# A change to a kernel

A Trainium2 kernel in raw Bass. Each change is traced through the code before it is run; then its result is given, and at the end why.

## The inputs

From the reference program:

~~~python
D_MODEL = 1024
BATCH = 1
SEQ = 256
DEPTH = 1
CHUNK = 64
Q_BLOCK = 128
SB_HEADS = 8
SB_HEAD_DIM = D_MODEL // SB_HEADS
SB_WIDTH = SB_HEADS * SB_HEAD_DIM
RET_HEADS = 4
RET_KEY_DIM = D_MODEL // RET_HEADS
RET_VAL_DIM = D_MODEL // RET_HEADS
RET_QK_WIDTH = RET_HEADS * RET_KEY_DIM
RET_WIDTH = RET_HEADS * RET_VAL_DIM
ROPE_BASE = 10000.0
EPS = 1e-6
SPLIT_SIZES = (SB_WIDTH, SB_WIDTH, SB_WIDTH, SB_WIDTH,
               RET_QK_WIDTH, RET_QK_WIDTH, RET_WIDTH, RET_WIDTH,
               D_MODEL, D_MODEL)
IN_COLS = sum(SPLIT_SIZES)
SPLIT_POINTS = tuple(int(v) for v in np.cumsum(SPLIT_SIZES)[:-1])
MLA_HEADS = 8
QK_NOPE = 64
QK_ROPE = 32
QK_HEAD = QK_NOPE + QK_ROPE
V_HEAD = 64
Q_LORA = 256
KV_LORA = 128
ROPE_THETA = 10000.0
RWKV_HEADS = 8
RWKV_HEAD = 64
RWKV_DIM = RWKV_HEADS * RWKV_HEAD
DECAY_LORA = 64
AAA_LORA = 64
GATE_LORA = 128
GN_EPS = 64e-5
PEER_HEADS = 8
N_KEYS = 128
N_EXPERTS = N_KEYS * N_KEYS
D_KEY = 256
HALF_KEY = D_KEY // 2
TOPK = 16
def setup_inputs(seed=0):
    out = dict(first_inputs(seed))
    for name, value in second_inputs(seed + 1).items():
        if name != "x":
            out[name + "_2"] = value
    return out
def setup_inputs(seed=0):
    import zlib
    import numpy as np
    out = dict(_drawn_inputs(seed))
    spreads = {}
    factors = {'b_merge': 8.0,
     'sb_q_gain': 8.0,
     'sb_k_gain': 8.0,
     'ret_out_gain': 3.529,
     'norm_mix_2': 5.083,
     'q_a_norm_2': 64.0,
     'w_uq_2': 17.644,
     'kv_a_norm_2': 64.0,
     'q_norm_2': 64.0,
     'k_norm_2': 64.0,
     'w_decay_up_2': 64.0,
     'w_aaa_up_2': 3.545,
     'aaa_base_2': 5.002,
     'k_k_2': 64.0,
     'k_a_2': 7.525,
     'r_k_2': 4.091,
     'ln_x_w_2': 64.0,
     'ln_x_b_2': 200.0,
     'norm_ffn_2': 39.168,
     'w_ukv_2': 5.022,
     'w_o_mla_2': 4.987,
     'decay_base_2': 8.0,
     'w_query_2': 8.0,
     'sub_keys1_2': 8.0,
     'sub_keys2_2': 8.0,
     'expert_down_2': 8.0,
     'expert_up_2': 8.0}
    for name, (base, spread) in spreads.items():
        noise = np.random.default_rng([zlib.crc32(name.encode()), seed]).standard_normal(out[name].shape)
        drawn = base * np.exp(spread * noise) if base else spread * noise
        out[name] = __import__('jax').numpy.asarray(drawn.astype(out[name].dtype))
    for name, factor in factors.items():
        out[name] = (out[name] * factor).astype(out[name].dtype)
    return out
~~~

## The kernel

This version passes the check below. Parts that the changes do not touch are left out, as marked.

~~~python
from contextlib import ExitStack, contextmanager
import numpy as np
import concourse.bass as bass
from concourse import mybir
from concourse.alu_op_type import AluOpType as ALU
F32 = mybir.dt.float32
I32 = mybir.dt.int32
U32 = mybir.dt.uint32
F32R = mybir.dt.float32r
ACT = mybir.ActivationFunctionType
AX = mybir.AxisListType.X
P = 128
S = 256
TT = S // P
D = 1024
KT = D // P
CW = 512
# ... lines 18 to 20 left out
MLA_H, NOPE, ROPE, VH, QH = 8, 64, 32, 64, 96
Q_LORA, KV_LORA = 256, 128
RH, RN = 8, 64
RD = RH * RN
# ... lines 25 to 27 left out
NEG = -1e30
# ... lines 29 to 40 left out
class Queue:
    name = "queue"
    def __init__(self, eng, sem):
        self.eng, self.sem, self.count = eng, sem, 0
        self.i, self.per, self.seen = None, 0, {}
    def after(self, *marks):
        for m in marks:
            if m.i is None:
                if self.seen.get(id(m.sem), 0) >= m.base:
                    continue
                if self.i is None:
                    self.seen[id(m.sem)] = m.base
            assert m.base > 0
            self.eng.wait_ge(m.sem, m.value())
        return self.eng
    def mark(self, instruction):
        instruction.then_inc(self.sem, 1)
        self.count += 1
        return self.now()
    def now(self):
        return Mark(self.sem, self.count, self.i, self.per)
class Count:
# ... lines 63 to 65 left out
    def mark(self, instruction):
        instruction.then_inc(self.sem, self.step)
        self.count += self.step
        return self.now()
    def now(self, back=0):
        assert self.count >= back * self.step
        return Mark(self.sem, self.count - back * self.step, self.i, self.per)
# ... lines 73 to 87 left out
def constants():
# ... lines 89 to 91 left out
    c = {"ident": np.eye(P), "negtri": -(s >= t).astype(np.float32), "negones": -np.ones((P, P)),
         "lt": lt, "ltbias": np.concatenate([(1 - lt) * NEG, np.zeros((P, P)), (1 - lt) * NEG], 1)}
    tok = np.arange(S, dtype=np.float32)[:, None]
# ... lines 95 to 98 left out
    full = np.arange(S)
# ... lines 100 to 117 left out
    causal = np.where(t <= s, 0.0, NEG)
    c["causal"] = np.concatenate([causal, np.zeros((P, P)), causal], 1)
    c["iota"] = np.broadcast_to(t * 1.0, (P, P))
    inv = np.float32(10000.0) ** (-np.arange(ROPE // 2, dtype=np.float32) / np.float32(ROPE // 2))
    c["invf"] = np.broadcast_to(inv[None, :], (P, ROPE // 2))
    second = {k: np.asarray(v, np.float32) for k, v in c.items()}
    return first, second
def pack(tables):
    at, where = 0, {}
    for k, v in tables.items():
        where[k] = (at, v.shape[1])
        at += v.shape[1]
# ... lines 130 to 133 left out
def program(nc, ctx, I, out):
# ... lines 135 to 147 left out
    block_done = arrivals("block_done", 1)
    taken = [arrivals("taken_dve", 1), arrivals("taken_act", 1)]
    start_in, first_in, merge_in = arrivals("start_in"), arrivals("first_in"), arrivals("merge_in")
    second_in, third_in = arrivals("second_in"), arrivals("third_in")
    NP = 6
# ... lines 153 to 161 left out
    cursor = [(nc.sbuf_base + 63) // 64 * 64]
    def carve(name, *shape, dt=F32):
        n = int(np.prod(shape)) * 4
        t = nc.alloc_sbuf_tensor_at(name, [P, *shape], dt, offset=cursor[0])
        cursor[0] += (n + 31) // 32 * 32
        assert cursor[0] <= nc.sbuf_usable_end, (name, cursor[0])
        return t.ap()
    bank = [ctx.enter_context(nc.psum_tensor(f"bank{b}", [P, CW], F32)).ap() for b in range(8)]
    def fence():
        marks = [q.now() for q in everyone]
        for q in everyone:
            q.after(*marks)
        return marks
    ident = carve("ident", P)
    hT_at = cursor[0]
    hT = carve("hT", KT, S)
    slot_at = cursor[0]
    slot = [carve(f"slot{j}", KT * CW) for j in range(2)]
    stat = carve("stat", 192)
    col = carve("col", 3)
    cT, cs = carve("cT", KT), carve("cs", KT)
    gain1 = carve("gain1", KT)
    modT = carve("modT", 8, KT)
    lasting_top = cursor[0]
    X = carve("X", TT, D)
    gt = carve("gt", D)
    persistent_top = cursor[0]
    def load(dst, src, count, q=sp):
        return count.mark(q.eng.dma_start(dst, src, allow_slow_non_contiguous=True))
# ... lines 191 to 195 left out
    load(ident, table("ident"), start_in)
# ... lines 197 to 199 left out
    def slot_view(j, k, n):
        return slot[j][:, 0:k * n].rearrange("p (k n) -> p k n", k=k)
    def load_chunk(src, c, i=None):
# ... lines 203 to 205 left out
        slot_in[j].mark(sp.eng.dma_start(slot_view(j, src.shape[1], src.shape[2]), src))
    def used(blocks):
        blocks_behind.append(blocks + (blocks_behind[-1] if len(blocks_behind) > 2 else 0))
    def stream(W, starts_widths, blocks=2):
        for a, n in starts_widths:
            c = len(blocks_behind) - 2
            load_chunk(W[:, a:a + n].rearrange("(k p) n -> p k n", p=P), c)
            used(blocks)
    def stream_loop(W, c0, pairs):
        c = len(blocks_behind) - 2
        with engine_loop(nc, pairs, (sp,), {slot_in[0]: 16, slot_in[1]: 16}) as (i, _):
            for j in range(2):
                load_chunk(W[:, bass.ds(i * 2 * CW + c0 + j * CW, CW)].rearrange("(k p) n -> p k n", p=P), c + j, i)
        for _ in range(2 * pairs):
            used(2)
    w_in, w_in2 = I["w_in"][0], I["w_in_2"][0]
    MLA_IN = Q_LORA + KV_LORA + ROPE
    GATES = MLA_IN + 3 * RD + 64 + 64 + 128
    stream(w_in, [(0, CW), (CW, CW)])
# ... lines 225 to 233 stand in the diff
    stream(I["w_query_2"][0], [(CW * j, CW) for j in range(4)])
    for c in slot_in:
        c.count = 0
    for k, v in enumerate((1.0, EPS, GN_EPS)):
        col_ready = dve.mark(dve.eng.memset(col[:, k:k + 1], v))
    for _ in range(2):
        taken[0].mark(dve.after(dve.now()).memset(stat[:, 190:191], 0.0))
        dve.after(taken[0].now())
        taken[1].mark(act.after(col_ready).copy(stat[:, 191:192], col[:, 0:1]))
        act.after(taken[1].now())
    next_slot, next_bank = [0], [0]
    def next_chunk():
        j = next_slot[0]
        next_slot[0] = 1 - j
        slot_in[j].count += 16
        return j, slot_in[j].now()
    def open_block(t, arrived):
        b = next_bank[0]
        next_bank[0] = (b + 1) % 4
        pe.after(arrived, taken[t].now(1))
        return bank[b]
    def token_block(lhs, w, t, arrived):
        sums = open_block(t, arrived)[:, 0:w.shape[2]]
        for k in range(w.shape[1]):
            mm = pe.eng.matmul(sums, lhsT=lhs[:, k, t * P:(t + 1) * P], rhs=w[:, k, :],
                               start=(k == 0), stop=(k == w.shape[1] - 1))
        return sums, block_done.mark(mm)
    def project(lhs, kn, n, take, parts=1, before=None):
        j, arrived = next_chunk()
        w = slot_view(j, kn, n * parts)
        for part in range(parts):
            for t in range(TT):
# ... lines 266 to 271 stand in the diff
        return taken[1].mark(act.after(done).copy(dst, sums))
    def rstd(dst, sums, n, eps_col, *after):
        m = act.mark(act.after(*after).activation(dst, sums, ACT.Sqrt, bias=col[:, eps_col:eps_col + 1],
                                                  scale=1.0 / n))
        return dve.mark(dve.after(m).reciprocal(dst, dst))
    bank_read = {b: [] for b in range(4, 8)}
    def transposes(dst, tiles, ready, scale=None, bias=None, size=4):
        marks = []
        for g in range(0, len(tiles), size):
            b = 4 + (g // size) % 4
            pe.after(*ready, *bank_read[b])
            n = size
            for k in range(n):
                tr = pe.eng.transpose(bank[b][:, k * P:(k + 1) * P], tiles[g + k], ident)
# ... lines 286 to 292 left out
            bank_read[b] = [m]
            if bias is not None:
                m = dve.mark(dve.after(m).tensor_tensor(to, to, bias(g, n), ALU.add))
            marks.append(m)
        return marks
    def features(tmp, gain, bias, *ready):
        for t in range(TT):
            m = act.mark(act.after(*ready).activation(tmp[:, t, :], X[:, t, :], ACT.Square,
                                                      accum_out=stat[:, t:t + 1]))
        r = rstd(stat[:, 2:4], stat[:, 0:2], D, 1, m)
        m = dve.mark(dve.after(r).tensor_tensor(tmp, X, stat[:, 2:4].unsqueeze(2).broadcast_to([P, TT, D]),
                                                ALU.mult))
        tiles = [tmp[:, t, k * P:(k + 1) * P] for t in range(TT) for k in range(KT)]
        def of(v):
            return lambda g, n: v[:, g % KT:g % KT + n].unsqueeze(2).broadcast_to([P, n, P])
        return transposes(lambda g, n: hT[:, g % KT:g % KT + n, (g // KT) * P:(g // KT + 1) * P], tiles, [m],
                          of(gain), of(bias) if bias is not None else None)
    P1 = carve("P1", TT, 10, D)
# ... lines 311 to 323 left out
    work_top = cursor[0]
    h_ready = features(P1[:, :, Q_, :], gain1, None, start_loaded)
    c_ready = act.mark(act.after(start_loaded).activation(cs, cT, ACT.Silu))
    AW, PIECES = 256, ((0, 1), (2,), (3, 4), (5,))
    ada_w = [P1[:, a // 3, RQ + 2 * (a % 3):RQ + 2 * (a % 3) + 2, :].rearrange("p g d -> p (g d)")
             .rearrange("p (k n) -> p k n", k=KT) for a in range(NP)]
# ... lines 330 to 333 left out
    def load_piece(a, i):
        at = i * (NP * AW) + a * AW
        ada_in[a].mark(act.eng.dma_start(ada_w[a], w_ada[:, bass.ds(at, AW)].rearrange("(k p) n -> p k n", p=P)))
        ada_in[a].mark(act.eng.dma_start(ada_b[a][0:1, :], I["b_ada_2"][:, bass.ds(at, AW)]))
# ... lines 338 to 341 left out
    pe.after(*h_ready)
    dve.after(c_ready, *h_ready)
    act.after(*h_ready)
    def turn_a(i, start, load_next):
        piece_done, row_done = {}, {}
        def sum_pieces(b):
            for a in PIECES[b]:
                acc, w = ada_acc[a], ada_w[a]
                m = dve.mark(dve.after(start[ada_in[a]], start[pe]).tensor_scalar(acc, w[:, 0, :], cs[:, 0:1], None, ALU.mult))
                for k in range(1, KT):
# ... lines 352 to 368 left out
        for j in range(2):
            def take(part, t, sums, done):
                take_copy(P1c[:, t, bass.ds(i * (2 * CW) + j * CW, CW)], t, sums, done)
                sum_rows(2 * j + t)
                store_rows(2 * j + t)
            project(hT, KT, CW, take, before=lambda b: sum_pieces(2 * j + b))
    with engine_loop(nc, 3, (pe, dve, act),
                     {pe: 6, dve: 54, block_done: 4, taken[0]: 2, taken[1]: 2, slot_in[0]: 16, slot_in[1]: 16,
                      **{c: 32 for c in ada_in}, **{c: 16 for c in mod_out}}) as (i, start):
        turn_a(i, start, True)
    turn_a(3, {c: c.now() for c in (pe, *ada_in, *mod_out)}, False)
    mod_stored = [c.now() for c in mod_out]
    fenced = fence()
    act.after(taken[0].now(), taken[1].now())
    dve.after(taken[0].now(), taken[1].now())
    sq = P1[:, :, M1:M2 + 1, :]
    sums = stat[:, 0:32].rearrange("p (t g h) -> p t g h", t=TT, g=2)
    for t in range(TT):
        m = act.mark(act.eng.activation(sq[:, t], P1[:, t, Q_:K_ + 1, :], ACT.Square))
        m = dve.mark(dve.after(m).tensor_reduce(sums[:, t], sq[:, t].rearrange("p g (h d) -> p g h d", h=SB_H), AX, ALU.add))
# ... lines 389 to 391 left out
    cursor[0] = work_top
# ... lines 393 to 400 left out
    ret_gain, bmerge = carve("ret_gain", D), carve("bmerge", 2 * D)
# ... lines 402 to 406 left out
    with engine_loop(nc, 4, (pe, dve, act),
                     {pe: 8, dve: 14, act: 8, block_done: 4, taken[0]: 2, taken[1]: 2,
# ... lines 409 to 419 left out
        def turned(j):
            b = bank[4 + j]
            pe.after(n[j])
            for g in range(2):
                for t in range(TT):
                    m = pe.eng.transpose(b[:, (2 * g + t) * P:(2 * g + t + 1) * P], sb_n[j][:, t, g, :], ident)
# ... lines 426 to 462 left out
        for c in range(2):
            project(hT, KT, CW, lambda part, t, sums, done: take_copy(
                P1c[:, t, bass.ds(i * (2 * CW) + RQ * D + c * CW, CW)], t, sums, done),
# ... lines 466 to 468 left out
    fence()
    act.after(*[c.now() for c in taken])
    dve.after(*[c.now() for c in taken])
    m = act.mark(act.eng.activation(P1[:, :, RG, :], P1[:, :, RG, :], ACT.Silu))
    gate_ready = dve.mark(dve.after(m, merge_loaded).tensor_tensor(
        P1[:, :, RG, :], P1[:, :, RG, :], ret_gain.unsqueeze(1).broadcast_to([P, TT, D]), ALU.mult))
# ... lines 475 to 478 left out
    with engine_loop(nc, 2, (pe, dve, act),
                     {pe: 8, dve: 16, act: 4, block_done: 4, taken[0]: 2, taken[1]: 2,
# ... lines 481 to 493 left out
        def turned(j):
            for g in range(2):
                b = bank[4 + 2 * j + g]
                pe.after(n[j])
                for h in range(2):
                    for t in range(TT):
                        m = pe.eng.transpose(b[:, (2 * h + t) * P:(2 * h + t + 1) * P], ret_n[j][:, t, g, h, :], ident)
# ... lines 501 to 526 left out
        for c in range(2):
            project(hT, KT, CW, lambda part, t, sums, done: take_copy(
                P1c[:, t, bass.ds(i * (2 * CW) + M1 * D + c * CW, CW)], t, sums, done),
                before=lambda b: before(2 * c + b))
    fence()
    act.after(*[c.now() for c in taken])
    dve.after(*[c.now() for c in taken])
    cursor[0] = work_top
    oaT, obT = carve("oaT", KT, S), carve("obT", KT, S)
    def tiles_of(x):
        return [x[:, t, k * P:(k + 1) * P] for t in range(TT) for k in range(x.shape[2] // P)]
    def to_features(dst, x, *ready):
        n = x.shape[2] // P
        return transposes(lambda g, c: dst[:, g % n:g % n + c, (g // n) * P:(g // n + 1) * P], tiles_of(x), ready,
                          size=min(n, 4))
    oa_ready = to_features(oaT, P1[:, :, G_, :])
# ... lines 543 to 559 left out
    def take_gated(gate, merged, aside, add, ready):
        def take(c, t, sums, done):
            at = slice(c * CW, (c + 1) * CW)
            to = aside if add else merged
            if t == 0:
                m = taken[0].mark(dve.after(done, ready).tensor_tensor(to[:, t, at], sums, gate(t, at), ALU.mult))
            else:
                m = taken[1].mark(act.after(done).copy(aside[:, t, at], sums))
                m = dve.mark(dve.after(m, ready).tensor_tensor(to[:, t, at], aside[:, t, at], gate(t, at), ALU.mult))
            if add:
                m = dve.mark(dve.after(m).tensor_tensor(merged[:, t, at], merged[:, t, at], aside[:, t, at], ALU.add))
            last["merged"] = m
        return take
    def take_residual(aside, gate=None):
        def take(c, t, sums, done):
            at = slice(c * CW, (c + 1) * CW)
            x, s = X[:, t, at], aside[:, t, at]
            if t == 1:
                done = taken[1].mark(act.after(done).copy(s, sums))
                sums = s
            if gate is None:
                m = dve.after(done).tensor_tensor(x, x, sums, ALU.add)
            else:
                m = dve.after(done).tensor_tensor(s, sums, gate[:, at], ALU.mult)
            m = taken[0].mark(m) if t == 0 else dve.mark(m)
            if gate is not None:
                m = dve.mark(dve.after(m).tensor_tensor(x, x, s, ALU.add))
        return take
    merged, aside = P1[:, :, Q_, :], P1[:, :, K_, :]
    pe.after(*oa_ready)
    for c in range(2):
        take = take_gated(lambda t, at: P1[:, t, M1, at], merged, aside, False, merge_ready)
        project(oaT, KT, CW, lambda part, t, sums, done: take(c, t, sums, done))
    act.after(last["merged"])
    ob_ready = to_features(obT, ret_o, ret_ready)
    pe.after(*ob_ready)
    for c in range(2):
        take = take_gated(lambda t, at: P1[:, t, M2, at], merged, aside, True, merge_ready)
        project(obT, KT, CW, lambda part, t, sums, done: take(c, t, sums, done))
    m_ready = to_features(hT, merged, last["merged"])
    pe.after(*m_ready)
    for c in range(2):
        take = take_residual(aside)
        project(hT, KT, CW, lambda part, t, sums, done: take(c, t, sums, done))
    fence()
    for q in everyone + (sp,):
        q.after(*[c.now() for c in taken])
    act.after(*mod_stored)
    cursor[0] = persistent_top
    P2 = carve("P2", TT, w_in2.shape[1])
    upto, below, shift, carry = (carve(n, P) for n in ("upto", "below", "shift", "carry"))
# ... lines 611 to 617 stand in the diff
    mla_weights = cursor[0]
    w_uq, w_ukv = carve("w_uq", 2, MLA_H * QH), carve("w_ukv", 1, MLA_H * (NOPE + VH))
    lora = carve("lora", RD)
    w_gate = carve("w_gate", RD)
    base_rows = carve("base_rows", 2, RD)
    ones_row = carve("ones_row", P)
    vec = {n: carve(n, RD) for n in ("k_k_2", "k_a_2", "r_k_2", "ln_x_w_2", "ln_x_b_2")}
    mu_at = cursor[0]
    mu = carve("mu", 3 * RD + 256)
    block2_top = cursor[0]
    mods = mod_rows[0:48, :]
# ... lines 629 to 637 stand in the diff
        return (v if len(v.shape) == 1 else v.rearrange("h d -> (h d)")).partition_broadcast(P)
    load(pos, I["positions_2"].rearrange("a (t p) -> p (a t)", p=P), second_in, act)
    for name, ap in (("q_a_norm_2", qa_gain), ("kv_a_norm_2", kva_gain), ("q_norm_2", q_gain), ("k_norm_2", k_gain)):
        load(ap, spread(name), second_in, act)
    load(w_uq, I["w_uq_2"][0].rearrange("(k p) n -> p k n", p=P), second_in, act)
    load(w_ukv, I["w_ukv_2"][0].rearrange("(k p) n -> p k n", p=P), second_in, act)
    load(lora[0:64, :], I["w_decay_up_2"][0], second_in, act)
    load(lora[64:128, :], I["w_aaa_up_2"][0], second_in, act)
    load(w_gate, I["w_gate_up_2"][0], second_in, act)
    load(base_rows[0:1, 0, :], I["decay_base_2"], second_in, act)
    load(base_rows[0:1, 1, :], I["aaa_base_2"], second_in, act)
# ... lines 649 to 678 stand in the diff
    tmp = carve("tmp", TT, MLA_H * P)
    Qm, KVm = carve("Qm", TT, MLA_H * QH), carve("KVm", TT, MLA_H * P)
    qh, kh = carve("qh", TT, MLA_H, QH), carve("kh", TT, MLA_H, QH)
    cs2 = carve("cs2", 4, TT * ROPE // 2)
    ropet = [carve(f"ropet{j}", TT, MLA_H, ROPE // 2) for j in range(2)]
    for t in range(TT):
        for j, (c0, n) in enumerate(((0, Q_LORA), (Q_LORA, KV_LORA), (Q_LORA + KV_LORA, ROPE))):
            m = act.mark(act.eng.activation(tmp[:, t, 0:n], P2[:, t, c0:c0 + n], ACT.Square,
                                            accum_out=stat[:, 48 + 2 * j + t:49 + 2 * j + t]))
            act.after(m)
    for j, n in enumerate((Q_LORA, KV_LORA, ROPE)):
        r = rstd(stat[:, 48 + 2 * j:50 + 2 * j], stat[:, 48 + 2 * j:50 + 2 * j], n, 1, m)
    for t in range(TT):
        for j, (c0, n, g) in enumerate(((0, Q_LORA, qa_gain), (Q_LORA, KV_LORA, kva_gain))):
            m = dve.mark(dve.after(r).scalar_tensor_tensor(lat[:, t, c0:c0 + n], P2[:, t, c0:c0 + n],
# ... lines 694 to 700 stand in the diff
    c3 = two_pi - c1 - c2
    magic = 1.5 * 2.0 ** 23
    angle, turns, cosv, sinv = (cs2[:, k, :] for k in range(4))
    posf = stat[:, 60:62]
    m = dve.mark(dve.eng.tensor_copy(posf, pos))
    m = dve.mark(dve.after(m).tensor_tensor(angle.rearrange("p (t n) -> p t n", t=TT), posf.unsqueeze(2).broadcast_to([P, TT, ROPE // 2]),
                                            invf.unsqueeze(1).broadcast_to([P, TT, ROPE // 2]), ALU.mult))
# ... lines 708 to 712 left out
    m = dve.mark(dve.after(m).tensor_scalar(cosv, angle, np.pi / 2, None, ALU.add))
    m = dve.mark(dve.after(m).tensor_scalar(turns, cosv, np.pi, -two_pi, ALU.is_gt, ALU.mult))
    m = dve.mark(dve.after(m).tensor_tensor(cosv, cosv, turns, ALU.add))
    m = dve.mark(dve.after(m).tensor_scalar(cosv, cosv, pi, -pi, ALU.min, ALU.max))
    m = act.mark(act.after(m).activation(cs2[:, 2, :], cosv, ACT.Sin))
# ... lines 718 to 723 stand in the diff
        for t in range(TT):
            sums, done = token_block(latT, w_uq[:, :, half * n:(half + 1) * n], t, second_loaded)
            take_copy(Qm[:, t, half * n:(half + 1) * n], t, sums, done)
    for half in range(2):
        for t in range(TT):
            sums, done = token_block(latT[:, 2:3, :], w_ukv[:, :, half * CW:(half + 1) * CW], t, second_loaded)
# ... lines 730 to 735 stand in the diff
    m = act.mark(act.after(m).activation(sqQ, Qv, ACT.Square))
    st = [stat[:, 64 + 16 * k:80 + 16 * k] for k in range(3)]
    sv = [x.rearrange("p (t h) -> p t h", t=TT) for x in st]
    dve.after(m)
# ... lines 740 to 744 left out
    for k, n in enumerate((NOPE, ROPE, NOPE)):
# ... lines 746 to 751 left out
    for dst, src, f, g, n, at_ in ((qh, Qv, 0, q_gain[:, 0:NOPE], NOPE, 0), (qh, Qv, 1, q_gain[:, NOPE:], ROPE, NOPE),
# ... lines 753 to 758 left out
    def rope(dst, x, heads):
        R = ROPE // 2
# ... lines 761 to 777 left out
        m = dve.mark(dve.eng.tensor_copy(dst[:, :, :, R:], b))
        dve.after(m)
        return m
    rope_c = carve("rope_c", TT, MLA_H, ROPE // 2)
    rope(qh[:, :, :, NOPE:], qh[:, :, :, NOPE:], MLA_H)
# ... lines 783 to 788 stand in the diff
    mla_w = [carve(f"mla_w{j}", 3 * P) for j in range(4)]
    om = tmp[:, :, 0:MLA_H * VH]
    st4 = stat[:, 112:144].rearrange("p (j n) -> p j n", j=4)
    P2c = P2
    pe.after(heads_ready)
    dve.after(heads_ready)
    with engine_loop(nc, 2, (pe, dve, act),
                     {pe: 16, dve: 40, act: 12, block_done: 4, taken[0]: 2, taken[1]: 2,
                      slot_in[0]: 16, slot_in[1]: 16}) as (i, start):
        ready, tr, sm, wm = {}, {}, {}, {}
        dve.after(start[pe], start[act])
        act.after(start[pe], start[dve])
        def staged(j):
            for t in range(TT):
                for g, x in enumerate((qh, kh)):
                    ready[j] = dve.mark(dve.eng.tensor_copy(mla_i[j][:, t, g, :],
                                                            x[:, t, bass.ds(i * 4 + j, 1), :].rearrange("p a d -> p (a d)")))
        def turned(j):
            b = bank[4 + j]
            pe.after(ready[j])
            for g in range(2):
                for t in range(TT):
                    m = pe.eng.transpose(b[0:QH, (2 * g + t) * P:(2 * g + t + 1) * P], mla_i[j][:, t, g, :], ident)
# ... lines 812 to 814 left out
        def scores(j):
# ... lines 816 to 819 left out
            m = dve.mark(dve.after(m).tensor_tensor(mla_s[j], z[:, 0:3 * P], causal, ALU.add))
# ... lines 821 to 827 left out
        def by_keys(j):
            b = bank[4 + j]
            pe.after(sm[j])
            for k in range(3):
                m = pe.eng.transpose(b[:, k * P:(k + 1) * P], mla_w[j][:, k * P:(k + 1) * P], ident)
# ... lines 833 to 849 left out
        for c in range(2):
            project(hT, KT, CW, lambda part, t, sums, done: take_copy(
                P2[:, t, bass.ds(i * (2 * CW) + (GATES + c * CW), CW)], t, sums, done),
# ... lines 853 to 855 left out
    fence()
    for q in everyone:
        q.after(*[c.now() for c in taken])
    omT = hT.rearrange("p k n -> p (k n)")[:, 0:4 * S].rearrange("p (k n) -> p k n", k=4)
    om_ready = to_features(omT, om)
    for t in range(TT):
        g = P2[:, t, GATES:]
        gates2_ready = act.mark(act.eng.activation(g, g, ACT.Sigmoid))
    fence()
    cursor[0] = block2_top
    RW = carve("RW", TT, 3 * RD + 256)
    beta, kappa = carve("beta", TT, RD), carve("kappa", TT, RD)
    arT = carve("arT", 4, 2, S)
    betaT, kappaT = carve("betaT", 4, S), carve("kappaT", 4, S)
    ldT = carve("ldT", 2, S)
    WT = carve("WT", 4, S)
    Gend = carve("Gend", 4, 4)
    temps = cursor[0]
    sg, a_, kk, kx = (carve(n, TT, RD) for n in ("sg", "a", "kk", "kx"))
    cursor[0] = mla_weights
    alpha, u0 = carve("alpha", TT, RD), carve("u0", TT, RD)
    cursor[0] = mu_at
    states = carve("states", 4, 4, RN)
    U = hT.rearrange("p k n -> p (k n)")[:, TT * RD:].rearrange("p (t n) -> p t n", t=TT)
    r_, k_, v_ = (RW[:, :, j * RD:(j + 1) * RD] for j in range(3))
    y = P2[:, :, MLA_IN:MLA_IN + RD]
    g_ = P2[:, :, MLA_IN + RD:MLA_IN + 2 * RD]
    NM = P2[:, :, MLA_IN + 2 * RD:MLA_IN + 3 * RD]
    rho = NM
    pe.after(second_loaded, ones_row_ready)
    dve.after(third_loaded)
    pool.after(third_loaded)
    for j, n in enumerate((CW, CW, CW, 256)):
        for t in range(TT):
            b = side_bank()
            at_ = slice(MLA_IN + j * CW, MLA_IN + j * CW + n)
            m = pe.eng.matmul(bank[b][:, 0:n], lhsT=shift, rhs=P2[:, t, at_], start=True, stop=(t == 0))
            if t == 1:
                m = pe.eng.matmul(bank[b][:, 0:n], lhsT=carry, rhs=P2[:, 0, at_], start=False, stop=True)
            m = pe.mark(m)
            d = RW[:, t, j * CW:j * CW + n]
            m = dve.mark(dve.after(m).tensor_tensor(d, bank[b][:, 0:n], mu[:, j * CW:j * CW + n], ALU.mult))
            bank_read[b] = [m]
            m = pool.mark(pool.after(m).tensor_tensor(d, d, P2[:, t, at_], ALU.add))
    shifted = m
    m = act.mark(act.after(shifted).activation(RW[:, :, 3 * RD:3 * RD + 64], RW[:, :, 3 * RD:3 * RD + 64], ACT.Tanh))
    m = act.mark(act.eng.activation(RW[:, :, 3 * RD + 128:], RW[:, :, 3 * RD + 128:], ACT.Sigmoid))
    m = to_features(ldT, RW[:, :, 3 * RD:], m, shifted)
    pe.after(*m)
    for t in range(TT):
        tok = slice(t * P, (t + 1) * P)
        for which, dst in ((0, sg), (1, a_)):
            rows = slice(64 * which, 64 * which + 64)
            b = side_bank()
            pe.eng.matmul(bank[b], lhsT=ldT[rows, 0, tok], rhs=lora[rows, :], start=True, stop=False)
            m = pe.mark(pe.eng.matmul(bank[b], lhsT=ones_row[0:1, :], rhs=base_rows[0:1, which, :], start=False, stop=True))
            low_ready = act.mark(act.after(m).activation(dst[:, t, :], bank[b], ACT.Sigmoid))
            bank_read[b] = [low_ready]
        b = side_bank()
        m = pe.mark(pe.eng.matmul(bank[b], lhsT=ldT[:, 1, tok], rhs=w_gate, start=True, stop=True))
        bank_read[b] = [act.mark(act.after(m).copy(g_[:, t, :], bank[b]))]
    def both(v):
        return v.unsqueeze(1).broadcast_to([P, TT, RD])
# ... lines 919 to 937 left out
    for t in range(TT):
        b = side_bank(low_ready)
# ... lines 940 to 942 left out
        bank_read[b] = [e1]
        b = side_bank()
        m = pe.mark(pe.eng.matmul(bank[b], lhsT=below, rhs=sg[:, t, :], start=True, stop=True))
        e2 = act.mark(act.after(m, kk_ready).activation(alpha[:, t, :], bank[b], ACT.Exp))
        bank_read[b] = [e2]
    b = side_bank()
# ... lines 949 to 954 left out
    bank_read[b] = [gend_ready]
# ... lines 956 to 960 left out
    f1 = to_features(arT[:, :, 0, :], alpha, a_ready)
    f2 = to_features(arT[:, :, 1, :], rho, r_ready)
    f3 = to_features(kappaT, kappa, k_ready)
    f4 = to_features(betaT, beta, b_ready)
    fence()
    cursor[0] = temps
# ... lines 967 to 973 left out
    for t in range(TT):
        for src, lt_, le_ in ((betaT, AT, D1), (kappaT, BT, D2)):
            for q in range(2):
                b = side_bank()
# ... lines 978 to 986 left out
                bank_read[b] = [m]
        for q in range(2):
            b = side_bank()
# ... lines 990 to 997 left out
            bank_read[b] = [m]
# ... lines 999 to 1002 left out
    with engine_loop(nc, 5, (pe, dve, act), {pe: 4, dve: 6, act: 2}) as (i, start):
# ... lines 1004 to 1008 left out
        def carry_wait(t):
            pe.eng.matmul(bank[6 + t][:, 0:P], lhsT=ident, rhs=ident, start=True, stop=True)
        t1 = []
        for t in range(TT):
# ... lines 1013 to 1019 left out
            t1.append(act.mark(act.after(m).copy(T1_[:, t].rearrange("p h n -> p (h n)"), bank[4 + t])))
# ... lines 1021 to 1032 left out
    fence()
    side[0] = 0
    vh = v_.rearrange("p t (h n) -> p t h n", h=RH)
    for t in range(TT):
        b = side_bank()
# ... lines 1038 to 1043 left out
        bank_read[b] = [bv_ready]
        for cp in range(2):
            b = side_bank()
# ... lines 1047 to 1053 left out
            bank_read[b] = [w_ready]
        b = side_bank(bv_ready)
# ... lines 1056 to 1061 left out
        bank_read[b] = [u_ready]
# ... lines 1063 to 1065 left out
    for c in range(4):
        t, rows = c // 2, HALF[c % 2]
        for q in range(2):
            b = side_bank(st_ready)
# ... lines 1070 to 1076 left out
            bank_read[b] = [m]
# ... lines 1078 to 1080 left out
        b = side_bank(us_ready)
# ... lines 1082 to 1089 left out
        bank_read[b] = [m]
# ... lines 1091 to 1094 left out
    for t in range(TT):
        b = side_bank(us_ready, st_ready)
# ... lines 1097 to 1102 left out
        y_ready = act.mark(act.after(m, bonus_ready).copy(y[:, t, :], bank[b]))
        bank_read[b] = [y_ready]
        for q in range(2):
            b = side_bank()
# ... lines 1107 to 1113 left out
            m = dve.mark(dve.after(m, y_ready).tensor_tensor(yq, yq, bank[b][:, 0:4 * RN].rearrange("p (h n) -> p h n", h=4),
                                                             ALU.add))
            bank_read[b] = [m]
            y_marks.append(m)
    ys = stat[:, 96:112]
# ... lines 1119 to 1125 stand in the diff
    m = dve.mark(dve.after(m).tensor_scalar(ys, ys, -1.0 / RN, None, ALU.mult))
    yc = tt(dve, yh, yh, each(ysv), ALU.add, m)
    m = act.mark(act.after(yc).activation(ysq, y, ACT.Square))
    m = dve.mark(dve.after(m).tensor_reduce(ysv, by_head(ysq), AX, ALU.add))
    m = rstd(ys, ys, RN, 2, m)
    m = tt(dve, yh, yh, each(ysv), ALU.mult, m)
    m = tt(dve, y, y, both(vec["ln_x_w_2"]), ALU.mult, m)
    m = tt(dve, y, y, both(vec["ln_x_b_2"]), ALU.add, m)
# ... lines 1134 to 1146 stand in the diff
    pe.after(*to_features(hT, merged, last["merged"]))
    dve.after(second_loaded)
    for c in range(2):
        take = take_residual(aside, gt)
        project(hT, KT, CW, lambda part, t, sums, done: take(c, t, sums, done))
    fence()
    for q in everyone:
        q.after(*[c.now() for c in taken])
    cursor[0] = persistent_top
    down_tile = [slot[0][:, j * D:(j + 1) * D] for j in range(4)]
    up_tile = [slot[1][:, j * D:(j + 1) * D] for j in range(4)]
    x_saved = load(I["x_dram"].rearrange("(t p) d -> p t d", p=P), X, x_out, act)
    cursor[0] = lasting_top
    hot = [carve(f"hot{j}", 2, 4, P) for j in range(4)]
    cursor[0] = lasting_top
    dT_low = [carve(f"dT_low{j}", KT, P) for j in range(2)]
    dT_high = [carve(f"dT_high{j}", KT, P) for j in range(2)]
    raw = [carve(f"raw{j}", KT, P) for j in range(2)]
    cursor[0] -= 2 * 4 * D
    up_hi = [carve(f"up_high{j}", D) for j in range(2)]
    hT_high = carve("hT_high", KT, S)
    gl = [carve(f"gl{j}", S) for j in range(2)]
    sel_at = cursor[0]
    A_high, A_low = ([carve(f"{n}{j}", S) for j in range(2)] for n in ("A_high", "A_low"))
    cursor[0] = sel_at
    selT = carve("selT", 3, S)
    iota = carve("iota_keys", P)
    coeff_at = max(cursor[0], sel_at + 4 * 4 * S)
    cursor[0] = hT_at
    hT_low = carve("hT_low", KT, S)
    cursor[0] = slot_at + 4 * KT * CW
    up_low = [carve(f"up_low{j}", D) for j in range(4)]
    cursor[0] = coeff_at
    C = carve("C", N_KEYS, S)
    assert coeff_at >= persistent_top
    EARLY = 32
    cursor[0] = coeff_at + 4 * EARLY * S
# ... lines 1184 to 1186 left out
    peer_loaded = load(iota, table("iota"), peer_in, act)
    qT, sc = carve("qT", 2 * PEER_H, S), carve("sc", TT * PEER_H, 2, N_KEYS)
    tmp = carve("peer_tmp", TT, D)
    keys_ready = transposes(lambda g, n: keysT, [keys[:, 0, :], keys[:, 1, :]], [peer_loaded], size=2)
    h_ready = features(tmp, modT[:, 7, :], modT[:, 3, :])
    pe.after(*h_ready, *keys_ready)
    scv = sc.rearrange("p (t h) a n -> p t h a n", t=TT)
    for c in range(4):
        j, arrived = next_chunk()
        w = slot_view(j, KT, CW)
        q_ready = []
        for t in range(2):
            sums = open_block(t, arrived).rearrange("p (a n) -> p a n", a=2)
            for a in range(2):
                for k in range(KT):
                    mm = pe.eng.matmul(sums[:, a, :], lhsT=w[:, k, (2 * t + a) * P:(2 * t + a + 1) * P], rhs=hT[:, k, :],
                                       start=(k == 0), stop=(k == KT - 1))
            q_ready.append(take_copy(qT[:, 4 * c + 2 * t:4 * c + 2 * t + 2, :], t, sums, block_done.mark(mm)))
        for t in range(TT):
            b = side_bank(*q_ready)
# ... lines 1207 to 1213 left out
            bank_read[b] = [sc_ready]
# ... lines 1215 to 1228 left out
    sp.after(block_done.now())
# ... lines 1230 to 1256 left out
    def three(o, lhs, lhs_high, rhs, rhs_high, start, stop):
        pe.eng.matmul(o, lhsT=lhs_high.bitcast(F32R), rhs=rhs_high.bitcast(F32R), start=start, stop=False,
                      skip_group_check=True)
        pe.eng.matmul(o, lhsT=lhs_high.bitcast(F32R), rhs=rhs.bitcast(F32R), start=False, stop=False,
                      skip_group_check=True)
        return pe.eng.matmul(o, lhsT=lhs.bitcast(F32R), rhs=rhs_high.bitcast(F32R), start=False, stop=stop,
                             skip_group_check=True)
    def turn(a, i, early=False):
# ... lines 1265 to 1269 left out
        for g in range(2):
            if a > 0:
                pe.after(Mark((down_high if early else down_low).sem, 2 * a - 1 + g, i, 8))
            for k in range(4):
                m = pe.eng.transpose(bank[4 + g][:, k * P:(k + 1) * P],
                                     down_tile[a % 4][:, (4 * g + k) * P:(4 * g + k + 1) * P], ident)
# ... lines 1276 to 1288 left out
    def down(a, i, early=False):
        b = bank[6 + a % 2][:, 0:S]
# ... lines 1291 to 1293 left out
        for k in range(KT):
            m = three(b, dT_low[a % 2][:, k, :], dT_high[a % 2][:, k, :], hT_low[:, k, :], hT_high[:, k, :],
                      k == 0, k == KT - 1)
# ... lines 1297 to 1304 left out
    fence()
    act.after(x_saved)
    pool.after(x_saved)
    m = dve.mark(high(dve, hT_high, hT))
    dve.after(m)
    pe.after(dve.mark(low(dve, hT_low, hT, hT_high)))
# ... lines 1311 to 1323 left out
    for b in (4, 5):
        bank_read[b] = [down_high.now()]
    for b in (6, 7):
        bank_read[b] = [gelu_done.now()]
# ... lines 1328 to 1336 left out
    with engine_loop(nc, TH // PAIRS, (dve,), {dve: 12}) as (i, start):
        def then(m):
            dve.after(dve.mark(m)).memset(stat[:, 190:191], 0.0)
        def sixteen(rows, values, v, at, rest):
# ... lines 1341 to 1343 left out
            for r in rows:
                dve.eng.max_index(at[:, r, 0:8], v[:, r, 0:8], values[:, r])
# ... lines 1346 to 1350 left out
            for r in rows:
                m = dve.eng.max_index(at[:, r, 8:16], v[:, r, 8:16], rest[:, r])
# ... lines 1353 to 1364 left out
        dve.mark(dve.after(dve.now()).memset(stat[:, 190:191], 0.0))
    dve.after(dve.now())
# ... lines 1367 to 1380 left out
    ranks = iota[:, 0:TOPK].unsqueeze(1).unsqueeze(1).broadcast_to([P, TH, TOPK, TOPK])
    sel_ready = []
    for a in range(2):
# ... lines 1384 to 1386 left out
        sel_ready.append(dve.mark(dve.after(m).tensor_reduce(sel_key[:, a], eq[a], AX, ALU.add)))
# ... lines 1388 to 1395 left out
    fence()
    iota8 = iota.unsqueeze(1).unsqueeze(1).broadcast_to([P, 2, 4, P])
# ... lines 1398 to 1419 left out
    with engine_loop(nc, S // 16 - 1, (pe, dve, pool, act), {pe: 4, dve: 8, pool: 4, act: 4}) as (i, start):
        sixteen_tokens(i + 1, [(Mark(pe.sem, start[pe].base - 3 + u, i, 4), Mark(act.sem, start[act].base - 3 + u, i, 4))
                               for u in range(4)])
    for u in range(4):
        apply(u, S // 16 - 1, Mark(act.sem, act.count - 3 + u))
    fence()
    def split_up(a, i):
# ... lines 1427 to 1432 left out
        for q, c, at in ((dve, up_split_dve, slice(0, CW)), (pool, up_split, slice(CW, D))):
            c.mark(low(q, up_low[a % 4][:, at], up_tile[a % 4][:, at], up_hi[a % 2][:, at]))
# ... lines 1435 to 1445 left out
    def up(a, i, stop=False):
        pe.after(of(weighed_done, a, i), of(up_split, a, i), of(up_split_dve, a, i))
        for t in range(TT):
            for half in range(2):
                at = slice(half * CW, (half + 1) * CW)
                m = three(bank[2 * t + half], A_low[a % 2][:, t * P:(t + 1) * P], A_high[a % 2][:, t * P:(t + 1) * P],
                          up_low[a % 4][:, at], up_hi[a % 2][:, at], a == 0, stop)
# ... lines 1453 to 1477 left out
    cursor[0] = coeff_at
    X_back, gt_back, scaled = carve("X_back", TT, D), carve("gt_back", D), carve("scaled", TT, D)
# ... lines 1480 to 1483 left out
    for t in range(TT):
        for half in range(2):
            at = slice(half * CW, (half + 1) * CW)
# ... lines 1487 to 1491 left out
def kernel(**inputs):
# ... lines 1493 to 1495 left out
    arrays, I = {}, {}
    def give(name, a):
        arrays[f"in_{name}_dram"] = a
        I[name] = nc.dram_tensor(f"in_{name}_dram", a.shape, mybir.dt.from_np(a.dtype), kind="ExternalInput").ap()
# ... lines 1500 to 1504 left out
    I["x_dram"] = nc.dram_tensor("x_dram", [S, D], F32, kind="Internal").ap()
    I["mod_dram"] = nc.dram_tensor("mod_dram", [1, 6 * D], F32, kind="Internal").ap()
# ... lines 1507 to 1509 left out
~~~

## The check

Each version is built for the chip and then run in the instruction-level simulator with its race detector on. The run must end, and the outputs must be finite and agree with the reference within bounds. A version can fail by a data race, a semaphore race, a deadlock, NaN or inf, wrong values, a read of memory that it has not written, or a refusal by the build. The simulator fills memory that was never written with NaN and refuses most reads of bytes that still belong to an earlier tile.

## Change 1, to the kernel above

~~~diff
--- before.py
+++ after.py
@@ -225,9 +225,9 @@
     stream_loop(w_in, 2 * CW, 9)
     for name in ("w_branch_sb", "w_branch_ret", "w_out"):
         stream(I[name][0], [(0, CW), (CW, CW)])
-    stream(w_in2, [(0, MLA_IN)] + [(MLA_IN + CW * j, CW) for j in range(3)] + [(MLA_IN + 3 * CW, 256)])
-    for j in range(4):
-        stream(w_in2, [(GATES + CW * j, CW)], 10 if j == 0 else 2)
+    stream(w_in2, [(0, MLA_IN), (MLA_IN, CW), (MLA_IN + CW, CW)])
+    stream(w_in2, [(MLA_IN + 2 * CW, CW)], 10)
+    stream(w_in2, [(MLA_IN + 3 * CW, 256)] + [(GATES + CW * j, CW) for j in range(4)])
     stream(I["w_o_mla_2"][0], [(0, D)], 4)
     stream(I["w_o_rwkv_2"][0], [(0, D)], 4)
     stream(I["w_out_2"][0], [(0, CW), (CW, CW)])
@@ -266,6 +266,11 @@
                 if before:
                     before(part * TT + t)
                 take(part, t, *token_block(lhs, w[:, :, part * n:(part + 1) * n], t, arrived))
+    def ahead(lhs, kn, n, parts=1):
+        j, arrived = next_chunk()
+        w = slot_view(j, kn, n * parts)
+        return [(part, t, *token_block(lhs, w[:, :, part * n:(part + 1) * n], t, arrived))
+                for part in range(parts) for t in range(TT)]
     def take_copy(dst, t, sums, done):
         if t == 0:
             return taken[0].mark(dve.after(done).tensor_copy(dst, sums))
@@ -611,7 +616,7 @@
     ends = carve("ends", 2)
     strict, incl, id64, a0 = (carve(n, RN) for n in ("strict", "incl", "id64", "a0"))
     levels = carve("levels", 6 * RN)
-    causal, iota, invf = carve("causal", 3 * P), carve("iota", P), carve("invf", ROPE // 2)
+    causal, invf = carve("causal", 3 * P), carve("invf", ROPE // 2)
     mod_rows = carve("mod_rows", P)
     pos = carve("pos", TT, dt=I32)
     qa_gain, kva_gain, q_gain, k_gain = carve("qa_gain", Q_LORA), carve("kva_gain", KV_LORA), carve("q_gain", QH), carve("k_gain", QH)
@@ -629,9 +634,23 @@
     load(mods, mod_dram.rearrange("a (r p) -> (a r) p", p=P), mod_in, act)
     load(mod_rows[48:56, :], I["norm_mix_2"][0].rearrange("(r p) -> r p", p=P), mod_in, act)
     mod_loaded = load(mod_rows[56:64, :], I["norm_ffn_2"][0].rearrange("(r p) -> r p", p=P), mod_in, act)
+    ones_row_ready = pool.mark(pool.eng.memset(ones_row[0:1, :], 1.0))
+    side = [0]
+    def side_bank(*ready):
+        b = 4 + side[0] % 4
+        side[0] += 1
+        pe.after(*bank_read[b], *ready)
+        return b
+    b = side_bank(mod_loaded)
+    m = pe.mark(pe.eng.transpose(bank[b][:, 0:64], mod_rows[0:64, :], ident[0:64, 0:64]))
+    m = dve.mark(dve.after(m).tensor_copy(modT.rearrange("p a k -> p (a k)"), bank[b][:, 0:64]))
+    bank_read[b] = [m]
+    for k, g in ((1, 6), (4, 7)):
+        gains = dve.mark(dve.after(m).scalar_tensor_tensor(modT[:, g, :], modT[:, k, :], 1.0, modT[:, g, :], ALU.add, ALU.mult))
+    h_ready = features(P2[:, :, 0:D], modT[:, 6, :], modT[:, 0, :], gains)
     for name, ap in (("upto", upto), ("below", below), ("shift", shift), ("carry", carry), ("ends", ends),
                      ("strict", strict), ("incl", incl), ("id64", id64), ("a0", a0), ("levels", levels),
-                     ("causal", causal), ("iota", iota), ("invf", invf)):
+                     ("causal", causal), ("invf", invf)):
         load(ap, table(name), second_in, act)
     def spread(name):
         v = I[name][0]
@@ -649,30 +668,15 @@
     second_loaded = load(gt, mod_dram[0, 2 * D:3 * D].partition_broadcast(P), second_in, act)
     for name, ap in list(vec.items()) + [("mu_shift_2", mu)]:
         third_loaded = load(ap, spread(name), third_in, act)
-    ones_row_ready = pool.mark(pool.eng.memset(ones_row[0:1, :], 1.0))
-    side = [0]
-    def side_bank(*ready):
-        b = 4 + side[0] % 4
-        side[0] += 1
-        pe.after(*bank_read[b], *ready)
-        return b
-    b = side_bank(mod_loaded)
-    m = pe.mark(pe.eng.transpose(bank[b][:, 0:64], mod_rows[0:64, :], ident[0:64, 0:64]))
-    m = dve.mark(dve.after(m).tensor_copy(modT.rearrange("p a k -> p (a k)"), bank[b][:, 0:64]))
-    bank_read[b] = [m]
-    for k, g in ((1, 6), (4, 7)):
-        gains = dve.mark(dve.after(m).scalar_tensor_tensor(modT[:, g, :], modT[:, k, :], 1.0, modT[:, g, :], ALU.add, ALU.mult))
-    h_ready = features(P2[:, :, 0:D], modT[:, 6, :], modT[:, 0, :], gains)
     pe.after(*h_ready)
     for q in (dve, act):
         q.after(*h_ready)
-    at = [0]
-    for n in (MLA_IN, CW, CW, CW, 256):
-        project(hT, KT, n, lambda part, t, sums, done: take_copy(P2[:, t, at[0]:at[0] + n], t, sums, done))
-        at[0] += n
+    def take_into(at, n):
+        return lambda part, t, sums, done: take_copy(P2[:, t, at:at + n], t, sums, done)
+    project(hT, KT, MLA_IN, take_into(0, MLA_IN))
     all_in = [c.now() for c in taken]
     dve.after(*all_in, second_loaded)
-    act.after(*all_in, second_loaded)
+    act.after(*all_in)
     lat = carve("lat", TT, Q_LORA + KV_LORA)
     latT = carve("latT", 3, S)
     kpe = carve("kpe", TT, 1, ROPE)
@@ -694,7 +698,7 @@
                                                            stat[:, 48 + 2 * j + t:49 + 2 * j + t], g, ALU.mult, ALU.mult))
         kpe_ready = dve.mark(dve.eng.scalar_tensor_tensor(
             kpe[:, t, 0, :], P2[:, t, Q_LORA + KV_LORA:MLA_IN], stat[:, 52 + t:53 + t], k_gain[:, NOPE:], ALU.mult, ALU.mult))
-    lat_ready = to_features(latT, lat, m)
+    lat_done = m
     two_pi, pi = 2 * np.pi, float(np.nextafter(np.float32(np.pi), np.float32(0)))
     c1 = 6.28125
     c2 = float(np.round((two_pi - c1) * 2.0 ** 21) / 2.0 ** 21)
@@ -718,6 +722,9 @@
     angles_ready = act.mark(act.eng.activation(sinv, angle, ACT.Sin))
     m = dve.mark(dve.eng.tensor_scalar(q_gain, q_gain, QH ** -0.5, None, ALU.mult))
     cos2, sin2 = (cs2[:, k, :].rearrange("p (t a n) -> p t a n", t=TT, a=1) for k in (2, 3))
+    project(hT, KT, CW, take_into(MLA_IN, CW))
+    lat_ready = to_features(latT, lat, lat_done)
+    project(hT, KT, CW, take_into(MLA_IN + CW, CW))
     pe.after(*lat_ready)
     for half in range(2):
         n = MLA_H * QH // 2
@@ -730,6 +737,7 @@
             take_copy(KVm[:, t, half * CW:(half + 1) * CW], t, sums, done)
     for q in (dve, act):
         q.after(*[c.now() for c in taken])
+    behind = [(take_into(at, n), ahead(hT, KT, n)) for at, n in ((MLA_IN + 2 * CW, CW), (MLA_IN + 3 * CW, 256))]
     Qv = Qm.rearrange("p t (h d) -> p t h d", h=MLA_H)
     KVv = KVm.rearrange("p t (h d) -> p t h d", h=MLA_H)
     sqQ = tmp[:, :, 0:MLA_H * QH].rearrange("p t (h d) -> p t h d", h=MLA_H)
@@ -783,6 +791,9 @@
     rope(kpe, kpe, 1)
     for t in range(TT):
         heads_ready = dve.mark(dve.eng.tensor_copy(kh[:, t, :, NOPE:], kpe[:, t].broadcast_to([P, MLA_H, ROPE])))
+    for take, blocks in behind:
+        for block in blocks:
+            take(*block)
     mla_i = [carve(f"mla_i{j}", TT, 2, QH) for j in range(4)]
     mla_T = [carve(f"mla_T{j}", 4, P) for j in range(4)]
     mla_s = [carve(f"mla_s{j}", 3 * P) for j in range(4)]
@@ -1119,7 +1130,9 @@
     ysv = ys.rearrange("p (t h) -> p t h", t=TT)
     cursor[0] = temps
     fence()
-    ysq = carve("ysq", TT, RD)
+    ysq, yT, aside = carve("ysq", TT, RD), carve("yT", 4, S), carve("aside2", TT, D)
+    pe.after(*om_ready)
+    mla_blocks = ahead(omT, 4, CW, parts=2)
     def each(v):
         return v.unsqueeze(3).broadcast_to([P, TT, RH, RN])
     m = dve.mark(dve.after(*y_marks).tensor_reduce(ysv, yh, AX, ALU.add))
@@ -1134,13 +1147,12 @@
     m2 = tt(pool, by_head(v_), by_head(v_), each(bonus.rearrange("p (t h) -> p t h", t=TT)), ALU.mult, bonus_ready)
     m = tt(dve, y, y, v_, ALU.add, m, m2)
     m = tt(dve, y, y, g_, ALU.mult, m)
-    fence()
-    cursor[0] = block2_top
-    yT, merged, aside = carve("yT", 4, S), carve("merged", TT, D), carve("aside2", TT, D)
-    y_ready = to_features(yT, y)
+    y_ready = to_features(yT, y, m)
+    merged = P2[:, :, GATES:GATES + D]
     gates2 = [lambda t, at, g=g: P2[:, t, GATES + g * D + at.start:GATES + g * D + at.stop] for g in range(2)]
-    pe.after(*om_ready)
-    project(omT, 4, CW, take_gated(gates2[0], merged, aside, False, gates2_ready), parts=2)
+    take = take_gated(gates2[0], merged, aside, False, gates2_ready)
+    for block in mla_blocks:
+        take(*block)
     act.after(last["merged"])
     pe.after(*y_ready)
     project(yT, 4, CW, take_gated(gates2[1], merged, aside, True, gates2_ready), parts=2)
~~~

### Trace

1. Hunks in order.
 - Stream list: `w_in2` chunks keep their order MLA_IN, CW, CW, CW, 256, four gates; the 10-block entry moves from the first gate chunk to the third CW chunk. Touches `blocks_behind`, `slot_in`.
 - `ahead`: takes one chunk, issues its token blocks on banks 0-3, returns them without a take. Touches `block_done`, `taken`, `next_bank`.
 - `iota` is no longer carved in the second block.
 - `side_bank`, the modT transposes and `features` move ahead of the `second_in` and `third_in` loads.
 - Only the MLA_IN chunk is projected at once; `act.after(all_in)` loses `second_loaded`.
 - `lat_ready` is deferred; two CW projections surround it.
 - `behind`: two `ahead` calls (CW at MLA_IN+1024, 256 at MLA_IN+1536) after the KV blocks.
 - Their takes run after `heads_ready`.
 - `ysq, yT, aside` are carved at `temps`; `mla_blocks = ahead(omT, 4, CW, parts=2)`.
 - A fence and a carve go away; `merged` becomes `P2[:, :, GATES:GATES + D]`.

2. Stream counts. `used(blocks)` appends a running total, with `c = len(blocks_behind) - 2`, so an entry is the number of blocks finished once that chunk is consumed. PE now consumes MLA_IN (2), CW (2), CW (2), then Q blocks 2 halves x 2 t = 4 and KV blocks 4, then the third CW chunk (2). The third CW entry must be 8 + 2 = 10, as written. The 256 chunk gives 2 and each gate 2. Chunk order and slot parity agree with the nine loads. This closes.

3. Removed `iota`. The only printed later uses are `ranks` and `iota8`, after `iota = carve("iota_keys", P)` with its own load. The second-block table list drops it as well. Closed by `load(iota, table("iota"), peer_in, act)`.

4. Moved features. `features` reads `X`, `stat`, `modT`. `gains` follows the `mod_loaded` transpose, and the last scalar_tensor_tensor is the mark passed in as ready. The transposes' evacuation uses `modT[:, 6]` behind it. `ones_row` has its carve above and its mark is awaited by `pe.after(second_loaded, ones_row_ready)`. The later loads target carved tables, not `P2[:, :, 0:D]`. This closes.

5. Lost ACT wait. Does ACT read a `second_in` table before anything orders it? Printed ACT work there is Square on P2, Sqrt with `col`, and Sin on `cosv`/`angle`, which come from DVE after `second_loaded`. `take_copy` on ACT reads PSUM. Weight reads on PE pass `second_loaded` as `arrived`. This closes for the printed lines.

6. Protocol of banks 0-3. `open_block` waits for `taken[t].now(1)`, that is count minus 1. Each `taken[t]` starts at 2 from the two warm-up marks. Block k of a given t (from 0) is taken by increment k+3. Banks go round in fours and t alternates, so t = 0 alternates between two banks: block n reuses the bank of block n-2. When every earlier block has been taken in program order, count = n+2 and the wait is n+1, exactly the take of block n-2. The margin is zero: the wait is right only if takes are recorded before the next block of that t but one.

7. First `ahead` in `behind` (third CW chunk). Let n be the t = 0 block index here. The last KV block, half 1, t = 0, is block n-1, with take value n+2; `take_copy(KVm[...])` has recorded it, so count = n+2. The first ahead block waits for n+1, the take of block n-2 (KV half 0). Its bank, say b+2, is free. For t = 1 the same holds on the other pair. Both are sound.

8. Second `ahead` (256 chunk). No take has been recorded since step 7, so count is still n+2. The t = 0 block is n+1 and reuses bank b, which held block n-1 (KV half 1, t = 0). The needed value is n+2, but `taken[t].now(1)` again gives n+1. By `seen`, that wait may even be skipped as already met. So PE starts `matmul(sums, ... start=True)` on bank b with no wait for DVE's `tensor_copy(KVm[:, 0, 512:1024], sums)`. The t = 1 block has the same gap against ACT's copy.

9. Could another edge supply it? `for q in (dve, act): q.after(*[c.now() for c in taken])` stands just above, but holds DVE and ACT, not PE. The other wait is `arrived`, from `slot_in`, raised by the DMA load. The load helper's lines 203 to 205 are left out; the printed counts it is fed, `blocks_behind`, are counts of blocks, and `block_done` rises on PE's own matmuls, carrying nothing from DVE or ACT that PE has not already waited for. Between the KV loop and `behind` no `pe.after` is printed. The ahead CW blocks in between only delay PE; sixteen matmuls give time, not order. The Trainium skill's PSUM page says a TensorE write and a VectorE or ScalarE access in the same bank and quadrant must be guarded by a semaphore, by bank. Here both touch bank b, all four quadrants, columns 0:256 overlapping. Nothing orders read before write: the question ends as a fault.

10. Deferred takes. When `take(*block)` finally runs, each waits for its own `done`, and the four blocks sit in four different banks, so the takes themselves read the right sums. Count then rises by 2 per t, and the loop's opens meet the normal offset again. No further fault.

11. Second use, `mla_blocks`. The preceding `fence()` makes PE wait for DVE and ACT queue marks, and the earlier `for q in everyone: q.after(... taken)` covers every take. Four blocks over four banks are safe. `omT` occupies hT floats 0:1024 and `U` starts at `TT * RD` = 1024, so they are disjoint. `pe.after(*om_ready)` precedes the call. The following `project(yT...)` opens with both takes per t recorded.

12. Space and the in-place gate. At `temps`: ysq 2*512 = 1024 floats, yT 1024, aside 2048, total 4096, equal to sg, a, kk, kx at 4*1024. It fits. `merged` equals the first gate's columns; each `tensor_tensor` reads and writes the same elements at the same indices, and gate 1 sits at GATES+D, untouched. `y_ready` is now ordered by `m`, replacing the fence. This closes.

13. Ranking. The only fault found is step 8: the 256-column ahead blocks overwrite banks whose KV copies PE never waits for. It is missing on every schedule as an ordering edge, though the copy will usually finish early, so values would probably be right. With the race detector on, the forecast is a data race on a PSUM bank between PE's matmul and the DVE (or ACT) copy of `KVm`'s second half.

Verdict before the run: it fails with a data race (chance of passing: 7 in 100).

### Result

The version failed with a data race.

~~~text
PsumBankConflict: PSUM bank conflict (core 0): PE WRITE(bank0) and the earlier DVE READ(bank0) both use PSUM bank 0, partitions 0-31, and nothing orders them: the earlier instruction is DVE instruction #413 and engine PE is only synchronized with DVE instructions through #412.
Prior Instruction I-2261 : DVE TensorCopy wait:S[block_done]>=65 out=[dt.float32@KVm_2111_set+512:[[2048, 128], [1, 512]]] in=[dt.float32@bank0_set:[[512, 128], [1, 512]]]  update:S[taken_dve]++1
Current Instruction I-2290 :  PE Matmult wait:S[slot0_in]>=256 out=[dt.float32@bank0_set:[[512, 128], [1, 256]]] in=[dt.float32@slot0_51_set:[[4096, 128], [1, 256]], dt.float32@hT_50_set:[[2048, 128], [1, 128]]] start_tensor_calc=True stop_tensor_calc=False tile_size=(128, 128) tile_position=(0, 0) 
Prior Instruction Traceback:
  File 
~~~

## Trying a fix

Step 8 found this. DVE #413 (I-2261, `KVm+512`, bank0) is KV half 1, t = 0; PE's I-2290, 256 columns wide, opens the second `ahead` there, synchronized only through #412. PE needs both current `taken` counts before `behind`; the adjacent wait supplies them, covering ACT's t = 1 copy too.

~~~diff
--- before.py
+++ after.py
@@ -736,5 +736,5 @@
             sums, done = token_block(latT[:, 2:3, :], w_ukv[:, :, half * CW:(half + 1) * CW], t, second_loaded)
             take_copy(KVm[:, t, half * CW:(half + 1) * CW], t, sums, done)
-    for q in (dve, act):
+    for q in (pe, dve, act):
         q.after(*[c.now() for c in taken])
     behind = [(take_into(at, n), ahead(hT, KT, n)) for at, n in ((MLA_IN + 2 * CW, CW), (MLA_IN + 3 * CW, 256))]
~~~

Every earlier take is recorded before the widened wait, so all four banks are free and the four `ahead` blocks fill one each. No count or carve changes. DVE and ACT need only finished KV blocks to raise `taken`, so no cycle arises. `mla_blocks` already has such a wait after the MLA loop. What remains is a fault the first one hid, in the reused `temps` space or in left-out lines. Chance of passing: 84 in 100.

The patched version passed the check.

The pass confirms the wait: all four banks are free before `behind` opens a block. It was not run on a chip. The patch cures the fault, with slightly more order than needed: the first `ahead` needed no new wait, and its blocks now also wait for the last KV copies. `open_block` still counts recorded takes, so a block opened while the latest take of its `t` is unrecorded needs such a wait too. A third untaken block of one `t` would reuse a bank whose take is not yet recorded, and no wait on the recorded counts covers that.

## Why change 1 failed

`taken[t].now(1)` in `open_block` guards a bank only when every earlier block of that `t`, the latest included, has recorded its take. Before the change `project` and the loops over the Q and KV halves saw to that, by recording the take as soon as each block was issued.

The rule comes from the message and from the Trainium skill's PSUM page: a semaphore guard by bank and quadrant. A chip is exposed too: overlapping accesses raise `PSUM_COLLISION` and spoil the read, and an early matmul overwrites sums not yet copied. How often the timing allows that was not measured.

The trace in hindsight. The forecast was right, and step 8 decided it: its recount of n+1 against n+2 holds. The last clause of step 6 is too weak: it asks only that a take be recorded before the next block of that `t` but one, yet with just the latest take outstanding the wait is already one short, which is the case that step 8 finds. Step 9 leaned on the left-out body of `load_chunk` for the `slot_in` path; the message settles that doubt for the reported pair. The t = 1 pair, PE against ACT's copy, has the same missing wait by the code but is not named in the message; the patched version orders it through `taken[1]`.

To carry over. When a change issues matmul blocks ahead of their evacuation, recompute each bank-reuse wait that is derived from a count of recorded takes, at every block that opens with an earlier take of its `t` unrecorded, here from the second block opened ahead for each `t`, and not just at the first block.
